# A change to a kernel

A Trainium2 kernel in Tile. Each change is traced through the code before it is run; then its result is given, and at the end why.

## The inputs

From the reference program:

~~~python
D_MODEL = 1024
BATCH = 1
SEQ = 128
DEPTH = 2
DEC_BATCH = 1
DEC_SEQ = 512
PAST_LEN = 128
GRID_W = 64
N_MIXERS = 2
N_A_LAYERS = (DEPTH + 1) // 2
N_B_LAYERS = DEPTH // 2
EXPAND = 2
E_WIDTH = EXPAND * D_MODEL
CHUNK_A = 128
G_A = 8
H_B = 8
D_K = 128
D_V = E_WIDTH // H_B
KW = H_B * D_K
VW = H_B * D_V
CONV_K = 5
CHUNK_B = 64
B_IN_WIDTH = 2 * KW + 2 * VW + 4 * H_B
DEEPNORM_ALPHA = (2.0 * DEPTH) ** 0.25
DEEPNORM_BETA = (8.0 * DEPTH) ** -0.25
LN_EPS = 1e-6
POS_BASE = 10000.0
kernel_name = "hybrid_gmlp_deltanet_diffusion_step"
_first_inputs = setup_inputs
_narrow_inputs = setup_inputs
~~~

The reference program's inputs, by name, type and shape:

~~~text
x_prompt: float32 [1, 128, 1024]
x_sample: float32 [1, 512, 1024]
state_delta: float32 [1, 1, 2, 8, 128, 256]
c: float32 [1, 1024]
c_ctx: float32 [1024]
w_ada: float32 [2, 1024, 3072]
b_ada: float32 [2, 3072]
ln_g: float32 [2, 1024]
ln_b: float32 [2, 1024]
a_w_in: float32 [1, 1024, 6144]
a_ln_g: float32 [1, 2048]
a_ln_b: float32 [1, 2048]
a_w_s: float32 [1, 8, 128, 128]
a_b_s: float32 [1, 8, 128]
a_w_out: float32 [1, 2048, 1024]
b_w_in: float32 [1, 1024, 6176]
b_conv_w: float32 [1, 5, 4096]
b_A_log: float32 [1, 2, 8]
b_dt_bias: float32 [1, 2, 8]
b_norm_g: float32 [1, 256]
b_w_out: float32 [1, 2048, 1024]
~~~

## The kernel

This version passes the check below. Parts that the changes do not touch are left out, as marked.

~~~python
import math
import concourse.bass as bass
import concourse.tile as tile
from concourse import mybir
F32 = mybir.dt.float32
F32R = mybir.dt.float32r
F16 = mybir.dt.float16
AF = mybir.ActivationFunctionType
ALU = mybir.AluOpType
PSUM = bass.MemoryType.PSUM
P = 128
D = 1024
E = 2048
KC = D // P
EC = E // P
NPR = 128
NSA = 512
NT = NPR + NSA
TT = NT // P
HALF = NT // 2
H = 8
DV = 256
CONV = 5
PADN = NT + 2
LN_EPS = 1e-6
ALPHA = (2.0 * 2) ** 0.25
GA = 0.7978845608028654
GB = 0.044715
LV = 7
NPP, NPT, NPX, NPS = 2, 3, 1, 2
# ... lines 31 to 36 stand in the diff
    return ap.bitcast(F32)
def two(ap):
    return ap.rearrange("p (a b) -> p a b", a=2)
# ... lines 40 to 52 stand in the diff
        self.lo_engines = lo_engines
        self.items, self.raw, self.parts, self.size, self.at = [], [], [], [], 0
    def add(self, ap, split=True):
        self.items.append((ap, split))
    def take(self, n=1):
        k, nc = self.k, self.k.nc
        last = min(self.at + self.raws, len(self.items))
        while len(self.raw) < last:
            ap, split = self.items[len(self.raw)]
            size = 1
            for d in ap.shape[1:]:
                size *= d
            w = k.t(self.pool, [P, D], F32, "wraw", bufs=self.raws)
            dst = w[:, 0:size]
            if len(ap.shape) == 3:
                dst = dst.rearrange("p (a b) -> p a b", a=ap.shape[1])
            nc.sync.dma_start(dst, ap)
            self.raw.append(w)
            self.size.append(size)
            self.parts.append(None)
        last = min(self.at + self.his, len(self.raw))
        for i in range(self.at, last):
            if self.items[i][1] and self.parts[i] is None:
                hl = [k.t(self.pool, [P, D], F32R, x, bufs=self.his) for x in ("whi", "wlo")]
                eng = self.lo_engines[i % len(self.lo_engines)]
                m = self.size[i]
                k.split(hl[0][:, 0:m], hl[1][:, 0:m], self.raw[i][:, 0:m], eng)
                self.parts[i] = hl
        out = [self.parts[i] or self.raw[i] for i in range(self.at, self.at + n)]
        self.at += n
        return out[0] if n == 1 else out
class Trunk:
# ... lines 85 to 88 left out
    def name(self, s):
        self.n += 1
        return f"{s}_{self.n}"
    def t(self, pool, shape, dt, tag, bufs=None):
        kw = {} if bufs is None else {"bufs": bufs}
        return pool.tile(shape, dt, tag=tag, name=self.name(tag), **kw)
    def pool(self, name, bufs=1, **kw):
        return self.tc.tile_pool(name=name, bufs=bufs, reuse_waits="tile", **kw)
    def dram(self, shape, name):
        return self.tc.dram_tile(shape, F32, name=self.name(name))
    def split(self, hi, lo, src, e_lo=None):
        self.nc.scalar.copy(hi, src)
        (e_lo or self.nc.vector).tensor_tensor(lo, src, f32(hi), op=ALU.subtract)
    def mm3(self, out, l_hi, l_lo, r_hi, r_lo, start, stop):
        mm = self.nc.tensor.matmul
        mm(out, l_hi, r_hi, start=start, stop=False)
        mm(out, l_lo, r_hi, start=False, stop=False)
        mm(out, l_hi, r_lo, start=False, stop=stop)
    def transpose(self, out, src, ident):
        self.nc.tensor.transpose(out, src, ident)
    def rstd(self, sp, var, eps, n=1):
        nc = self.nc
        ve = self.t(sp, [P, n], F32, f"ve{n}")
        nc.vector.tensor_scalar(ve, var, eps, None, op0=ALU.add)
        r = self.t(sp, [P, n], F32, f"rs{n}")
        nc.gpsimd.tensor_tensor(r, ve, self.mhalf[:, 0:n], op=ALU.pow)
        return r
    def gelu2(self, sp, dst, u, n):
        nc, t = self.nc, self.t
        sq = t(sp, [P, n], F32, f"gsq{n}")
        v = two(sq) if n == NT else sq
# ... lines 120 to 122 left out
        nc.scalar.activation(sq, sq, AF.Tanh, scale=GA)
        nc.vector.scalar_tensor_tensor(dst, v, 1.0, u, op0=ALU.add, op1=ALU.mult)
    def constants(self, cp, keep):
        nc, a, t = self.nc, self.a, self.t
        load = nc.sync.dma_start
        self.cT = t(cp, [P, KC, 2], F32, "cT")
        load(self.cT, a["cT"])
        self.sel2 = t(cp, [P, 2], F32, "sel2")
        load(self.sel2, a["sel2"])
        b_adaT = t(cp, [P, 2, KC, 2], F32, "badaT")
        load(b_adaT, a["b_adaT"])
        self.posr = t(cp, [P, 4, 8], F32, "posr")
        load(self.posr, a["posr"])
        self.posc = t(cp, [P, 4, 64], F32, "posc")
        load(self.posc, a["posc"])
# ... lines 138 to 140 left out
        nc.scalar.activation(th, self.cT, AF.Tanh, scale=0.5)
# ... lines 142 to 149 left out
    def late_constants(self, cp):
        nc, a, t = self.nc, self.a, self.t
        self.ident = t(cp, [P, P], F32, "ident")
        nc.sync.dma_start(self.ident, a["ident"])
        self.gate_d = [self.dram([2, D], "gate") for _ in range(2)]
        self.n1 = [self.dram([P, D], "n1") for _ in range(TT)]
    def mod_block(self, sp, pp):
        nc, t = self.nc, self.t
        ps = t(pp, [P, 512], F32, "pmod")
        wa = self.ws.take(2)
        for i in range(2):
            w = wa[i].rearrange("p (k n) -> p k n", k=4)
            for j in range(4):
                nc.tensor.matmul(ps[32 * j : 32 * j + 32, 0:256], self.sil[:, 4 * i + j, :], w[:, j, :],
                                 start=(i == 0), stop=(i == 1), tile_position=(0, 32 * j))
        m = t(sp, [P, 256], F32, "modsb")
        nc.scalar.copy(m, ps[:, 0:256])
        return m
    def mod_shift_scale(self, sp, pp, layer, kc):
        nc = self.nc
        m = self.mod_block(sp, pp)
        pt = self.t(pp, [P, 512], F32, "pmod")
# ... lines 172 to 176 left out
    def mod_gate(self, sp, pp, layer, blk):
        nc, t = self.nc, self.t
        m = self.mod_block(sp, pp)
        pg = t(pp, [P, 512], F32, "pmod")
        nc.tensor.matmul(pg[0:2, 0:256], self.sel2, m, start=True, stop=True)
        g = t(sp, [2, 256], F32, "grow")
        cols = slice(blk * 256, (blk + 1) * 256)
# ... lines 184 to 199 left out
        for c, sl in ((0, slice(0, NPR)), (1, slice(NPR, NT))):
# ... lines 201 to 203 left out
    def layer_a(self, py):
        tc, nc, a, t, pool = self.tc, self.nc, self.a, self.t, self.pool
        y = t(py, [P, EC, NT], F32, "y")
        with pool("a_v") as pv, pool("a_c") as pc:
            vh = t(pv, [P, TT, E], F32, "vh")
# ... lines 209 to 212 left out
            with (pool("a_pv", 5, space=PSUM) as ppv, pool("a_pm", 2, space=PSUM) as ppm,
# ... lines 214 to 217 left out
                for blk in range(4):
                    pt = [t(ppv, [P, 512], F32, "pacc") for _ in range(TT)]
                    for kc in range(KC):
# ... lines 221 to 224 left out
                        for i in range(TT):
                            sl = slice(i * P, (i + 1) * P)
# ... lines 227 to 237 left out
                    for i in range(TT):
                        dst = vh[:, i, blk * 512 : (blk + 1) * 512]
# ... lines 240 to 261 left out
            with (pool("a_pu", 2, space=PSUM) as ppu, pool("a_px", 1, space=PSUM) as ppx,
                  pool("a_pn", 2, space=PSUM) as ppm, pool("a_su", 2) as ps_):
                adas = [(0, KC + b) for b in range(4)] + [(1, b) for b in range(KC + 4)]
                for c in range(EC):
                    px = t(ppx, [P, 2 * 512], F32, "pmix")
                    pu = [t(ppu, [P, 2, 512], F32, "puz") for _ in range(2)]
                    for s in range(2):
                        w_hi, w_lo = (w.rearrange("p (k n) -> p k n", k=KC) for w in self.ws.take())
                        for n in range(2):
                            for kc in range(KC):
                                sl = slice(n * HALF, (n + 1) * HALF)
# ... lines 273 to 285 left out
                    nc.vector.scalar_tensor_tensor(
                        mx.rearrange("p (a b) -> p a b", a=TT), px[:, 0:NT].rearrange("p (a b) -> p a b", a=TT),
                        glnT[:, c : c + 1], bmap[:, c, None, :].broadcast_to([P, TT, P]), op0=ALU.mult, op1=ALU.add)
# ... lines 289 to 295 left out
    def out_phase(self, layer, get_y, finish):
        nc, a, t, pool = self.nc, self.a, self.t, self.pool
        with (pool("o_pa", 5, space=PSUM) as ppa, pool("o_pt", 3, space=PSUM) as pp,
              pool("o_y", 6) as psy, pool("o_s", 2) as ps_, pool("o_r", 1) as pr):
            rt = [t(pr, [P, D], F32, f"r{i}") for i in range(TT)]
            gates = [t(pr, [P, 2, 512], F32, f"gate{hf}") for hf in range(2)]
# ... lines 302 to 304 left out
            for hf in range(2):
                for c in range(2):
                    nc.sync.dma_start(gates[hf][:, c, :], self.gate_d[layer][c : c + 1, hf * 512 : (hf + 1) * 512]
                                      .broadcast_to([P, 512]))
                pt = [t(ppa, [P, 512], F32, "pacc") for _ in range(TT)]
                def mms(i, kc, ys, w):
                    sl = slice(i * P, (i + 1) * P)
                    self.mm3(pt[i], ys[0][:, sl], ys[1][:, sl], w[0][:, kc % 2, :], w[1][:, kc % 2, :],
# ... lines 313 to 319 left out
                def get(kc):
                    hi = t(psy, [P, NT], F32R, "yhi")
                    lo = t(psy, [P, NT], F32R, "ylo")
                    get_y(kc, hi, lo)
                    return hi, lo
                tail = 0 if hf == 0 else 4
                for kc in range(EC - tail):
                    if kc % 2 == 0:
                        w = [x.rearrange("p (k n) -> p k n", k=2) for x in self.ws.take()]
                    ys = get(kc)
                    for i in range(TT):
                        mms(i, kc, ys, w)
                if tail:
                    w2 = [[x.rearrange("p (k n) -> p k n", k=2) for x in b] for b in self.ws.take(2)]
                    yy = [get(kc) for kc in range(EC - tail, EC)]
                for i in range(TT):
# ... lines 336 to 338 left out
                    if hf == 1:
                        mv = t(ps_, [P, 2], F32, "omv")
                        nc.vector.bn_aggr(mv, stats[:, i])
                        r = self.rstd(ps_, mv[:, 1:2], LN_EPS)
# ... lines 343 to 345 left out
                        nc.scalar.activation(n, rt[i], AF.Identity, scale=r, bias=nm)
                        finish(i, n, pp, ps_)
# ... lines 348 to 359 left out
    def ln_rows(self, pool, layer, tag):
        nc, t = self.nc, self.t
        r = t(pool, [P, 2, D], F32, tag)
        nc.sync.dma_start(r, self.a["ln"][layer : layer + 1].broadcast_to([P, 2, D]))
        return r
    def out_a(self, y):
        nc, a, t = self.nc, self.a, self.t
        def get_y(kc, hi, lo):
            self.split(hi, lo, y[:, kc, :])
# ... lines 369 to 373 left out
        nc.vector.tensor_tensor(gs, st[:, :, 1, :], lnT[:, 0, :, None].broadcast_to([P, KC, 2]), op=ALU.mult)
        nc.vector.tensor_tensor(bs, st[:, :, 1, :], lnT[:, 1, :, None].broadcast_to([P, KC, 2]), op=ALU.mult)
        nc.vector.tensor_tensor(bs, bs, st[:, :, 0, :], op=ALU.add)
        def finish(i, n, pp, sp):
# ... lines 378 to 380 left out
            for q in range(2):
                pt = t(pp, [P, 4, P], F32, "ptr")
                for j in range(4):
                    kc = 4 * q + j
                    self.transpose(pt[:, j, :], n[:, kc * P : (kc + 1) * P], self.ident)
                for j in range(4):
                    kc = 4 * q + j
                    nc.scalar.activation(h[:, kc, :], pt[:, j, :], AF.Identity, scale=gs[:, kc, c : c + 1],
                                         bias=bs[:, kc, c : c + 1])
            sl = slice(i * P, (i + 1) * P)
            self.split(self.hT_hi[:, :, sl], self.hT_lo[:, :, sl], h)
        self.out_phase(0, get_y, finish)
    def layer_b(self):
        tc, nc, a, t, pool = self.tc, self.nc, self.a, self.t, self.pool
        self.ws.lo_engines = [nc.gpsimd]
        self.y_d = [self.dram([P, NT], "yd") for _ in range(EC)]
        self.e_d = [self.dram([P, H, P], "ed") for _ in range(TT)]
        self.kv_d = [self.dram([P, TT, P + DV], "kvd") for _ in range(H)]
        with (pool("b_pp", NPP, space=PSUM) as self.pp, pool("b_pt", NPT, space=PSUM) as self.pt,
              pool("b_px", NPX, space=PSUM) as self.px, pool("b_ps", NPS, space=PSUM) as self.psS, pool("b_c") as bc):
            self.masks = t(bc, [P, 4, P], F32, "masks")
            nc.sync.dma_start(self.masks, a["masks"])
            self.wm = t(bc, [P, LV + 1, 2, P], F16, "wm")
            nc.sync.dma_start(self.wm, a["wm"])
            self.id16 = t(bc, [P, P], F16, "id16")
            nc.scalar.copy(self.id16, self.ident)
            self.convw = t(bc, [P, H, 4, CONV], F32, "convw")
            nc.sync.dma_start(self.convw, a["convw"])
            self.ngT = t(bc, [P, 2], F32, "ngT")
            nc.sync.dma_start(self.ngT, a["ngT"])
            nc.vector.tensor_scalar(self.ngT, self.ngT, 0.5, None, op0=ALU.mult)
            self.scal = t(bc, [P, 6, TT, H], F32, "scal")
            self.neg = t(bc, [P, 2, TT, H], F32, "neg")
            self.beta = t(bc, [P, TT, 2, H], F32, "beta")
            with pool("b_g", 1) as bg, pool("b_g2", 2) as bg2:
                self.gates_b(bg, bg2)
            with pool("b_1", 1) as self.b1, pool("b_2", 2) as self.b2:
                self.xp = [t(self.b1, [P, NT + 6], F32, f"xp{i}") for i in range(2)]
# ... lines 419 to 431 stand in the diff
        w_hi, w_lo = (x[:, 0:256].rearrange("p (k n) -> p k n", k=KC) for x in w)
        abT = t(sp, [32, NT], F32, "abT")
        for n in range(2):
            ps = t(self.pp, [P, 512], F32, "pp")
            for kc in range(KC):
                sl = slice(n * HALF, (n + 1) * HALF)
                self.mm3(ps[0:32, 0:HALF], w_hi[:, kc, :], w_lo[:, kc, :], self.hT_hi[:, kc, sl],
                         self.hT_lo[:, kc, sl], kc == 0, kc == KC - 1)
            nc.scalar.copy(abT[:, n * HALF : (n + 1) * HALF], ps[0:32, 0:HALF])
        pa = t(self.pt, [P, TT, 2, 2 * H], F32, "pt")
        for c in range(TT):
            self.transpose(pa[:, c], abT[:, c * P : (c + 1) * P], self.ident[0:32, 0:32])
        rows = t(sp, [P, 2, 2 * H], F32, "abrow")
        nc.sync.dma_start(rows, a["arow"].broadcast_to([P, 2, 2 * H]))
        bcast = lambda r: r[:, None, :].broadcast_to([P, TT, 2 * H])
        shape = [P, TT, 2 * H]
        x = t(sp, shape, F32, "gx")
        nc.vector.tensor_tensor(x, pa[:, :, 0, :], bcast(rows[:, 1]), op=ALU.add)
        bt = self.beta.rearrange("p c d h -> p c (d h)")
        nc.scalar.activation(bt, pa[:, :, 1, :], AF.Tanh, scale=0.5)
        nc.vector.tensor_scalar(bt, bt, 0.5, 0.5, op0=ALU.mult, op1=ALU.add)
        ax = t(sp, shape, F32, "gax")
        nc.vector.scalar_tensor_tensor(ax, x, -1.0, x, op0=ALU.mult, op1=ALU.max)
        e = t(sp, shape, F32, "ge")
        nc.scalar.activation(e, ax, AF.Exp, scale=-1.0)
        d = t(sp, shape, F32, "gd")
# ... lines 458 to 460 left out
        s2 = t(sp, shape, F32, "gs2")
        nc.vector.tensor_tensor(s2, e, e, op=ALU.mult)
        acc = t(sp, shape, F32, "gacc")
        nc.vector.tensor_scalar(acc, s2, 2.0 / 15.0, 2.0 / 13.0, op0=ALU.mult, op1=ALU.add)
        for k in (11, 9, 7, 5, 3, 1):
            nc.vector.tensor_tensor(acc, acc, s2, op=ALU.mult)
            nc.vector.tensor_scalar(acc, acc, 2.0 / k, None, op0=ALU.add)
        nc.vector.tensor_tensor(acc, acc, e, op=ALU.mult)
        nc.vector.scalar_tensor_tensor(acc, x, 0.0, acc, op0=ALU.max, op1=ALU.add)
        ea = t(sp, [P, 2 * H], F32, "gea")
        nc.scalar.activation(ea, rows[:, 0], AF.Exp)
        g = t(sp, [P, 2, TT, H], F32, "gg")
        nc.vector.tensor_tensor(acc, acc, bcast(ea), op=ALU.mult)
        nc.vector.tensor_scalar(g.rearrange("p d c h -> p c d h"), acc.rearrange("p c (d h) -> p c d h", d=2),
# ... lines 475 to 477 left out
        m = self.masks
        pc = t(self.pt, [P, 6, TT * H], F32, "pt")
        for q, (lhs, dr) in enumerate(((m[:, 2], 0), (m[:, 3], 1), (m[:, 0], 0), (m[:, 1], 1), (ones, 0), (ones, 1))):
            nc.tensor.matmul(pc[:, q, :], lhs, g[:, dr].rearrange("p c h -> p (c h)"), start=True, stop=True)
        nc.scalar.activation(self.scal.rearrange("p q c h -> p q (c h)"), pc, AF.Exp)
        nc.vector.tensor_scalar(self.neg, self.scal[:, 0:2], -1.0, None, op0=ALU.mult)
        mr = t(sp, [P, 2, P], F32R, "gmr")
        nc.scalar.copy(mr, m[:, 0:2])
        ghi = t(sp, [P, 2, TT, H], F32R, "ghi")
        glo = t(sp, [P, 2, TT, H], F32R, "glo")
        self.split(ghi, glo, g)
        for c in range(TT):
            pd = [t(self.pt, [P, 4, P], F32, "pt") for _ in range(2)]
            for dr in range(2):
                for gi, gp in enumerate((ghi, glo)):
                    r = t(sp2, [P, H, P], F32R, "grhs")
                    (nc.gpsimd if gi else nc.vector).tensor_tensor(
                        r, m[:, 2 + dr, None, :].broadcast_to([P, H, P]),
                        f32(gp)[:, dr, c, :, None].broadcast_to([P, H, P]), op=ALU.mult)
                    for q in range(2):
                        nc.tensor.matmul(pd[q], mr[:, dr, :], r[:, 4 * q : 4 * q + 4, :],
                                         start=(dr == 0 and gi == 0), stop=(dr == 1 and gi == 1))
            ex = t(sp2, [P, H, P], F32, "gex")
            for q in range(2):
# ... lines 502 to 609 stand in the diff
            pe.append(x)
            A = t(b1, [P, 2, P], F32, "A")
            for d in range(2):
                nc.vector.scalar_tensor_tensor(A[:, d], g, self.beta[:, c, d, h : h + 1], m[:, 1 - d],
                                               op0=ALU.mult, op1=ALU.mult)
            A16 = t(b1, [P, 2, P], F16, "A16", bufs=5)
            nc.gpsimd.tensor_tensor(A16, A, self.ident[:, None, :].broadcast_to([P, 2, P]), op=ALU.add)
            L16 = t(b1, [P, 2, P], F16, "L16", bufs=5)
# ... lines 618 to 645 stand in the diff
                U[c] = x
            else:
# ... lines 648 to 691 stand in the diff
        def state(d):
            s = t(b1, [P, DV], F32, "S", bufs=3)
            nc.sync.dma_start(s, a["state"][d, h])
            hl = parts("S", 3)
            self.split(*hl, s)
            return s, hl
        def load(c):
            kv = t(b1, [P, P + DV], F32, "kv", bufs=4)
# ... lines 700 to 757 stand in the diff
                    nc.scalar.copy(s2, p2)
                    nc.sync.dma_start(self.o["new_state"][d, h], s2)
# ... lines 760 to 814 stand in the diff
            y = t(self.pyf, [P, NT], F32, "yf")
            nc.sync.dma_start(y, self.y_d[kc])
            self.split(hi, lo, y)
        with self.pool("ob_c") as pc, self.pool("ob_y", 3) as self.pyf:
            self.lnb = self.ln_rows(pc, 0, "lnb0")
            ln1 = self.ln_rows(pc, 1, "lnb1")
            def finish(i, n, pp, sp):
                nc.gpsimd.tensor_tensor(n, n, ln1[:, 0, :], op=ALU.mult)
                nc.vector.tensor_tensor(n, n, ln1[:, 1, :], op=ALU.add)
                dst = self.o["y_prompt"] if i == 0 else self.o["y_sample"][(i - 1) * P : i * P, :]
                nc.sync.dma_start(dst, n)
            self.out_phase(1, get_y, finish)
    def stream(self):
        s, a = self.ws, self.a
        def ada(layer, blk):
            for i in range(2):
                s.add(a["w_ada"][layer, blk, i], split=False)
        for kc in range(KC):
# ... lines 833 to 836 left out
            for kc in range(0, KC, 2):
                s.add(a["w_v"][blk, :, kc : kc + 2, :])
        adas = [(0, KC + b) for b in range(4)] + [(1, b) for b in range(KC + 4)]
        for c in range(EC):
            for i in range(2):
                s.add(a["w_uz"][c, i])
            ada(*adas[c])
        for hf in range(2):
# ... lines 845 to 863 stand in the diff
            with pool("a_y") as py, pool("a_k") as self.ca:
                self.constants(self.ca, self.cp)
                y = self.layer_a(py)
                self.out_a(y)
            if self.dbg == "h":
                nc.sync.dma_start(self.o["dbg"][0], f32(self.hT_hi))
                nc.sync.dma_start(self.o["dbg"][1], f32(self.hT_lo))
                return
# ... lines 872 to 881 left out
def layout(i):
# ... lines 883 to 887 left out
    a["xT"] = c_(x.T.reshape(KC, P, NT))
# ... lines 889 to 897 left out
    ss = w[..., : 2 * D].reshape(2, KC, P, 2, KC, P).transpose(0, 4, 2, 1, 3, 5).reshape(2, KC, P, KC, 256)
    gt = w[..., 2 * D :].reshape(2, KC, P, 4, 256).transpose(0, 3, 2, 1, 4)
    w = np.concatenate([ss, gt], axis=1)
# ... lines 901 to 916 left out
    q, k = (w[:, :, s : s + D].reshape(KC, P, H, 1, P) for s in (0, D))
    v, z = (w[:, :, s : s + E].reshape(KC, P, H, 2, P) for s in (2 * D, 2 * D + E))
    a["w_b"] = c_(np.concatenate([k, q, v, z], axis=3).transpose(2, 3, 1, 0, 4))
    a["w_ab"] = c_(w[:, :, 6144:].transpose(1, 0, 2))
    w = i["b_conv_w"][0]
    q, k = (w[:, s : s + D].reshape(CONV, H, 1, P) for s in (0, D))
    v = w[:, 2 * D :].reshape(CONV, H, 2, P)
    a["convw"] = c_(np.concatenate([k, q, v], axis=2).transpose(3, 1, 2, 0))
    a["arow"] = c_(np.stack([i["b_A_log"][0].reshape(16), i["b_dt_bias"][0].reshape(16)])[None])
    a["ngT"] = c_(i["b_norm_g"][0].reshape(2, P).T)
    a["state"] = c_(i["state_delta"][0, 0])
    p, f = r[:, None], r[None, :]
    a["ident"] = c_((p == f).astype(np.float32))
    a["masks"] = c_(np.stack([p > f, p < f, p <= f, p >= f], axis=1).astype(np.float32))
    wm = []
    for l in range(LV):
# ... lines 933 to 935 left out
        wm.append(np.stack([m, m.T], axis=1))
    wm.append(wm[0][:, ::-1])
    a["wm"] = c_(np.stack(wm, axis=1))
    return a
_OUTS = [("y_prompt", (NPR, D)), ("y_sample", (NSA, D)), ("new_state", (2, H, P, DV))]
def kernel(**inputs):
    import numpy as np
    import concourse.bacc as bacc
    from concourse.bass_utils import run_bass_kernel_spmd
    nc = bacc.Bacc("TRN2", target_bir_lowering=False, num_devices=1)
    arrays, a, o = {}, {}, {}
    for name, v in layout({k: np.asarray(v) for k, v in inputs.items()}).items():
        arrays[f"in_{name}"] = v
        a[name] = nc.dram_tensor(f"in_{name}", v.shape, mybir.dt.from_np(v.dtype), kind="ExternalInput").ap()
    for name, shape in _OUTS:
        o[name] = nc.dram_tensor(f"out_{name}", shape, F32, kind="ExternalOutput").ap()
# ... lines 952 to 954 left out
    return (r["out_y_prompt"].reshape(1, NPR, D), r["out_y_sample"].reshape(1, NSA, D),
            r["out_new_state"].reshape(1, 1, 2, H, P, DV))
~~~

## The check

Each version is built for the chip and then run in the instruction-level simulator with its race detector on. The run must end, and the outputs must be finite and agree with the reference within bounds. A version can fail by a data race, a semaphore race, a deadlock, NaN or inf, wrong values, a read of memory that it has not written, or a refusal by the build. The simulator fills memory that was never written with NaN and refuses most reads of bytes that still belong to an earlier tile. Tile gives a tile its slot at its first write; tiles of one tag take their slots in the order in which the code first writes them, while other ready work may be reordered; a deadlock over slots is found when the kernel is built.

## Change 1, to the kernel above

~~~diff
--- before.py
+++ after.py
@@ -31,6 +31,7 @@
 POOL_TAPS = 0
 ZLAG = 1
 RAWS = 2
+HIS = 2
 KQB, TUB, U16B, OB = 15, 6, 10, 10
 CUBIC = True
 def f32(ap):
@@ -40,13 +41,32 @@
 def tok(c):
     s = 0 if c == 0 else 2 + c * P
     return slice(s, s + P)
-def windows():
-    for w in range(-2, H + ZLAG):
-        yield [(f, w + d, n) for f, d, n in (("scan", 0, 15), ("chunks", 1, 41), ("head", 2, 9), ("head_out", -ZLAG, 6))
-               if 0 <= w + d < H]
+SLOTS = (("z", -1, 4), ("z", -1, 5), ("head", 2, 0), ("head", 2, 1), ("head", 2, 2), ("head", 2, 3))
+PIECES = {"scan": 52, "chunks": 116, "norm_o": 4, "gate_z": 4, "conv": 8, "post_k": 12, "post_q": 7, "post_v": 5}
+def stages():
+    n = len(SLOTS)
+    parts = []
+    for w in range(-2, H + 1):
+        at = lambda d: 0 <= w + d < H
+        add = lambda f, arg, t0, t1, k=None: parts.append((f, arg, k or PIECES[f], w + t0, w + t1))
+        for i, (kind, d, q) in enumerate(SLOTS):
+            if at(d):
+                add("project_" + kind, (w + d, q), i / n, (i + 1) / n, 17)
+                if kind == "head":
+                    add("conv", (w + d, q), (i + 1) / n, (i + 2) / n)
+                    add(("post_k", "post_q", "post_v", "post_v")[q], (w + d, q), (i + 2) / n, (i + 3) / n)
+                else:
+                    add("gate_z", (w + d, q), 2 / n + (q - 4) * 0.5 / n, 2 / n + (q - 3) * 0.5 / n)
+        if at(0):
+            add("scan", (w,), 0.0, 1.0)
+        if at(1):
+            add("chunks", (w + 1,), 0.0, 1.0)
+        if at(-1):
+            add("norm_o", (w - 1,), 0.0, 1 / n)
+    return parts
 def turns(parts):
-    return [(i, k) for _, i, k in sorted(((k + 0.5) / n, i, k) for i, (_, _, n) in enumerate(parts) for k in range(n))]
-PROJECTS = {"head": {0: 0, 2: 1, 4: 2, 6: 3}, "head_out": {1: 4, 3: 5}}
+    return [i for _, i in sorted((f + (k + 0.5) / n * (t - f), i) for i, (_, _, n, f, t) in enumerate(parts)
+                                 for k in range(n))]
 class Stream:
     def __init__(self, k, pool, raws, his, lo_engines):
         self.k, self.pool, self.raws, self.his = k, pool, raws, his
@@ -419,13 +439,18 @@
                 for x in self.xp:
                     nc.gpsimd.memset(x, 0.0)
                 self.nxp = 0
-                self.kq, self.ch, self.oo, self.ssq = {}, {}, {}, {}
-                for parts in windows():
-                    gens = [getattr(self, f)(h) for f, h, n in parts]
-                    for i, k in turns(parts):
-                        next(gens[i], None)
-                    for g in gens:
-                        assert next(g, None) is None
+                self.kq, self.ch, self.oo, self.ssq, self.acc, self.zz, self.f = {}, {}, {}, {}, {}, {}, {}
+                with tc.manual_schedule():
+                    parts = stages()
+                    gens = [getattr(self, f)(*arg) for f, arg, *_ in parts]
+                    count = [0] * len(gens)
+                    for i in turns(parts):
+                        count[i] += next(gens[i], 1) is None
+                    for i, g in enumerate(gens):
+                        count[i] += sum(1 for _ in g)
+                        want = count[i] + 1
+                        if parts[i][2] != want:
+                            print("PIECES", parts[i], want)
     def gates_b(self, sp, sp2):
         nc, a, t = self.nc, self.a, self.t
         w = self.ws.take()
@@ -502,108 +527,124 @@
                 nc.scalar.activation(ex[:, 4 * q : 4 * q + 4, :], pd[q], AF.Exp)
             nc.sync.dma_start(self.e_d[c], ex)
     def project(self, evac):
-        nc, t = self.nc, self.t
         w_hi, w_lo = (x.rearrange("p (k n) -> p k n", k=KC) for x in self.ws.take())
         for n in range(2):
-            ps = t(self.pp, [P, 512], F32, "pp")
+            ps = self.t(self.pp, [P, 512], F32, "pp")
             for kc in range(KC):
                 sl = slice(n * HALF, (n + 1) * HALF)
                 self.mm3(ps[:, 0:HALF], w_hi[:, kc, :], w_lo[:, kc, :], self.hT_hi[:, kc, sl],
                          self.hT_lo[:, kc, sl], kc == 0, kc == KC - 1)
-            evac(n, ps)
-    def conv_chunk(self, h, q):
-        nc, t = self.nc, self.t
+                if kc == KC - 1:
+                    evac(n, ps)
+                yield
+    def project_head(self, h, q):
+        nc = self.nc
         xp = self.xp[self.nxp % 2]
         self.nxp += 1
+        self.acc[h, q] = xp
         def evac(n, ps):
             if n == 0:
                 nc.scalar.copy(xp[:, 2 : 2 + NPR], ps[:, 0:NPR])
                 nc.scalar.copy(xp[:, 4 + NPR : 4 + HALF], ps[:, NPR:HALF])
             else:
                 nc.scalar.copy(xp[:, 4 + HALF : 4 + NT], ps[:, 0:HALF])
-        self.project(evac)
-        acc = t(self.b2, [P, PADN], F32, "cacc")
+        yield from self.project(evac)
+    def conv(self, h, q):
+        nc, t = self.nc, self.t
+        xp = self.acc[h, q]
+        acc = self.acc[h, q] = t(self.b2, [P, PADN], F32, "cacc")
         w = self.convw[:, h, q]
         nc.vector.tensor_scalar(acc, xp[:, 0:PADN], w[:, 0:1], None, op0=ALU.mult)
-        if POOL_TAPS:
-            tap = t(self.b1, [P, PADN], F32, "cth")
-            nc.gpsimd.tensor_scalar(tap, xp[:, 4 : 4 + PADN], w[:, 4:5], 0.0, op0=ALU.mult, op1=ALU.add)
-            nc.gpsimd.tensor_tensor(acc, acc, tap, op=ALU.add)
-        for i in range(1, CONV - POOL_TAPS):
+        yield
+        for i in range(1, CONV):
             nc.vector.scalar_tensor_tensor(acc, xp[:, i : i + PADN], w[:, i : i + 1], acc, op0=ALU.mult, op1=ALU.add)
+            yield
         th = t(self.b1, [P, PADN], F32, "cth")
         nc.scalar.activation(th, acc, AF.Tanh, scale=0.5)
+        yield
         nc.vector.scalar_tensor_tensor(acc, th, 1.0, acc, op0=ALU.add, op1=ALU.mult)
-        return acc
+        yield
     def sumsq(self, src, dst):
         junk = self.t(self.b1, [P, 256], mybir.dt.bfloat16, "junk")
         n = src.shape[-1]
         self.nc.scalar.activation(junk[:, 0:n], src, AF.Square, accum_out=dst)
-    def flip(self, src, use):
-        for c0, n in ((1, TT - 1), (0, 1)):
-            p = self.t(self.px, [P, 4, P], F32, "px")
+    def flip(self, src, c0):
+        p = self.t(self.px, [P, 4, P], F32, "px")
+        n = TT - 1 if c0 else 1
+        for c in range(n):
+            self.transpose(p[:, c, :], src(c0 + c), self.ident)
+        return p[:, 0:n, :]
+    def post_k(self, h, q):
+        nc, t = self.nc, self.t
+        b1, b2 = self.b1, self.b2
+        s = self.acc[h, q]
+        hi, lo = self.kq[h] = [t(b1, [P, TT, 2, P], F32R, x, bufs=3) for x in ("kqh", "kql")]
+        kn = t(b1, [P, TT, P], F32, "kn")
+        for c0 in (1, 0):
+            p = self.flip(lambda c: s[:, tok(c)], c0)
+            n = p.shape[1]
+            yield
+            ss = t(b2, [P, n], F32, f"ssk{n}")
             for c in range(n):
-                self.transpose(p[:, c, :], src(c0 + c), self.ident)
-            use(c0, p[:, 0:n, :])
-    def head(self, h):
-        nc, a, t = self.nc, self.a, self.t
-        b1, b2 = self.b1, self.b2
-        kq = self.kq[h] = [[t(b1, [P, 2, P], F32R, x, bufs=KQB) for x in ("kqh", "kql")] for _ in range(TT)]
-        ssk = t(b2, [P, TT], F32, "ssk")
-        ssq = self.ssq[h] = t(b1, [P, TT], F32, "ssq", bufs=4)
-        s = self.conv_chunk(h, 0)
+                self.sumsq(p[:, c, :], ss[:, c : c + 1])
+            rk = self.rstd(b2, ss, 4.0 * LN_EPS, n)
+            yield
+            nc.vector.tensor_tensor(kn[:, c0 : c0 + n, :], p, rk[:, :, None].broadcast_to([P, n, P]), op=ALU.mult)
+            yield
+        nc.sync.dma_start(self.kv_d[h][:, :, 0:P], kn)
+        for c0 in (1, 0):
+            p = self.flip(lambda c: kn[:, c, :], c0)
+            yield
+            sl = slice(c0, c0 + p.shape[1])
+            nc.scalar.copy(hi[:, sl, 0, :], p)
+            yield
+            nc.vector.tensor_tensor(lo[:, sl, 0, :], p, f32(hi)[:, sl, 0, :], op=ALU.subtract)
+            if c0:
+                yield
+    def post_q(self, h, q):
+        nc, t = self.nc, self.t
+        s = self.acc[h, q]
+        hi, lo = self.kq[h]
+        ssq = self.ssq[h] = t(self.b1, [P, TT], F32, "ssq", bufs=5)
+        s4 = s[:, tok(1).start : tok(4).stop].rearrange("p (c n) -> p c n", c=4)
+        self.split(hi[:, 1:TT, 1, :], lo[:, 1:TT, 1, :], s4, nc.gpsimd)
         yield
-        kn = t(b1, [P, TT, P], F32, "kn")
-        def unit_rows(c0, p):
-            n = p.shape[1]
-            for c in range(n):
-                self.sumsq(p[:, c, :], ssk[:, c0 + c : c0 + c + 1])
-            rk = self.rstd(b2, ssk[:, c0 : c0 + n], 4.0 * LN_EPS, n)
-            for c in range(n):
-                nc.vector.tensor_scalar(kn[:, c0 + c, :], p[:, c, :], rk[:, c : c + 1], None, op0=ALU.mult)
-        def back(c0, p):
-            for c in range(p.shape[1]):
-                hi, lo = kq[c0 + c]
-                nc.scalar.copy(hi[:, 0, :], p[:, c, :])
-                nc.vector.tensor_tensor(lo[:, 0, :], p[:, c, :], f32(hi)[:, 0, :], op=ALU.subtract)
-        self.flip(lambda c: s[:, tok(c)], unit_rows)
-        nc.sync.dma_start(self.kv_d[h][:, :, 0:P], kn)
-        self.flip(lambda c: kn[:, c, :], back)
+        self.split(hi[:, 0, 1, :], lo[:, 0, 1, :], s[:, tok(0)], nc.gpsimd)
         yield
-        s = self.conv_chunk(h, 1)
-        yield
-        for c in range(TT):
-            self.split(kq[c][0][:, 1, :], kq[c][1][:, 1, :], s[:, tok(c)], nc.gpsimd)
-        def squares(c0, p):
+        for c0 in (1, 0):
+            p = self.flip(lambda c: s[:, tok(c)], c0)
+            yield
             for c in range(p.shape[1]):
                 self.sumsq(p[:, c, :], ssq[:, c0 + c : c0 + c + 1])
-        self.flip(lambda c: s[:, tok(c)], squares)
+            yield
+    def post_v(self, h, q):
+        nc, t = self.nc, self.t
+        s = self.acc[h, q]
+        v = t(self.b1, [P, TT, P], F32, "v")
+        for c0 in (1, 0):
+            p = self.flip(lambda c: s[:, tok(c)], c0)
+            yield
+            nc.scalar.mul(v[:, c0 : c0 + p.shape[1], :], p, 0.5)
+            if c0:
+                yield
+        nc.sync.dma_start(self.kv_d[h][:, :, P * (q - 1) : P * q], v)
         yield
-        for q in range(2):
-            s = self.conv_chunk(h, 2 + q)
-            yield
-            v = t(b1, [P, TT, P], F32, "v")
-            def scale(c0, p):
-                nc.scalar.mul(v[:, c0 : c0 + p.shape[1], :], p, 0.5)
-            self.flip(lambda c: s[:, tok(c)], scale)
-            nc.sync.dma_start(self.kv_d[h][:, :, P * (1 + q) : P * (2 + q)], v)
-            yield
     def chunks(self, h):
         nc, a, t = self.nc, self.a, self.t
         b1, b2, pt = self.b1, self.b2, self.pt
         m = self.masks
-        kq = self.kq[h]
+        hi, lo = self.kq[h]
         R = range(TT)
         pe, ai, alo, T, U = [], [], [], [None] * TT, [None] * TT
         half = lambda: t(pt, [P, 2, P], F32, "pt")
         tu = lambda: t(b1, [P, 2, 2, P], F16, "TU", bufs=TUB)
-        for c in R:
+        def decayed(c):
             ex = t(b2, [P, P], F32, "ex")
             nc.sync.dma_start(ex, self.e_d[c][:, h, :])
             pg = half()
-            hi, lo = kq[c]
-            self.mm3(pg, hi[:, 0, :], lo[:, 0, :], hi, lo, True, True)
-            g = t(b2, [P, P], F32, "ge")
+            self.mm3(pg, hi[:, c, 0, :], lo[:, c, 0, :], hi[:, c], lo[:, c], True, True)
+            yield
+            g = t(b1, [P, P], F32, "ge")
             nc.vector.tensor_tensor(g, pg[:, 0], ex, op=ALU.mult)
             x = t(b1, [P, P], F32, "pe", bufs=10)
             nc.vector.tensor_tensor(x, pg[:, 1], ex, op=ALU.mult)
@@ -618,28 +659,32 @@
             nc.gpsimd.tensor_tensor(L16, A, A16, op=ALU.subtract)
             ai.append(A16)
             alo.append(L16)
+            yield
+        def single(c):
             p = half()
             for d in range(2):
-                nc.tensor.matmul(p[:, d], A16[:, d], self.id16, start=True, stop=True)
+                nc.tensor.matmul(p[:, d], ai[c][:, d], self.id16, start=True, stop=True)
             x = tu()
             nc.vector.tensor_tensor(x[:, 0], p, self.wm[:, 0], op=ALU.mult)
-            nc.gpsimd.tensor_tensor(x[:, 1], A16, self.wm[:, LV], op=ALU.mult)
+            nc.gpsimd.tensor_tensor(x[:, 1], ai[c], self.wm[:, LV], op=ALU.mult)
             T[c], U[c] = x[:, 0], x[:, 1]
             yield
-        def level_y(l, c):
+        def level_y(l, c, Y):
             p = half()
             for d in range(2):
                 nc.tensor.matmul(p[:, d], ai[c][:, d], T[c][:, d], start=True, stop=True)
-            y = t(b1, [P, 2, P], F16, "Y", bufs=4)
-            nc.vector.tensor_tensor(y, p, self.wm[:, l], op=ALU.mult)
-            return y
-        def level_tu(l, c, y):
+            yield
+            Y[c] = t(b1, [P, 2, P], F16, "Y", bufs=4)
+            nc.vector.tensor_tensor(Y[c], p, self.wm[:, l], op=ALU.mult)
+        def level_tu(l, c, Y):
+            y = Y[c]
             last = l == LV - 1
             p = t(pt, [P, 2, 2, P], F32, "pt")
             for d in range(2):
                 if not last:
                     nc.tensor.matmul(p[:, 0, d], U[c][:, d], y[:, d], start=True, stop=True)
                 nc.tensor.matmul(p[:, 1, d], y[:, d], U[c][:, d], start=True, stop=True)
+            yield
             if last:
                 x = t(b1, [P, 2, P], F16, "U16", bufs=U16B)
                 nc.scalar.copy(x, p[:, 1])
@@ -648,44 +693,64 @@
                 x = tu()
                 nc.scalar.copy(x, p)
                 T[c], U[c] = x[:, 0], x[:, 1]
-        for l in range(1, LV):
-            Y = [None] * TT
-            for c in range(TT + 1):
-                if c < TT:
-                    Y[c] = level_y(l, c)
-                if c > 0:
-                    level_tu(l, c - 1, Y[c - 1])
-                    yield
-        for c in R:
+        def newton(c):
             p = half()
             for d in range(2):
                 nc.tensor.matmul(p[:, d], U[c][:, d], self.id16, start=True, stop=True)
+            yield
             T[c] = t(b1, [P, 2, P], F16, "T16", bufs=2)
             nc.scalar.copy(T[c], p)
+            yield
             p = half()
             for d in range(2):
                 nc.tensor.matmul(p[:, d], ai[c][:, d], T[c][:, d], start=True, stop=False)
                 nc.tensor.matmul(p[:, d], alo[c][:, d], T[c][:, d], start=False, stop=False)
                 nc.tensor.matmul(p[:, d], self.id16, T[c][:, d], start=False, stop=True)
+            yield
             r = t(b1, [P, 2, P], F16, "R", bufs=2)
             nc.vector.tensor_tensor(r, self.ident[:, None, :].broadcast_to([P, 2, P]), p, op=ALU.subtract)
+            yield
             p = half()
             for d in range(2):
                 nc.tensor.matmul(p[:, d], r[:, d], U[c][:, d], start=True, stop=True)
+            yield
             d1 = t(b1, [P, 2, P], F16, "d1", bufs=2)
             nc.scalar.copy(d1, p)
+            yield
             p = half()
             for d in range(2):
                 nc.tensor.matmul(p[:, d], r[:, d], U[c][:, d], start=True, stop=False)
                 nc.tensor.matmul(p[:, d], r[:, d], d1[:, d], start=False, stop=True)
+            yield
             dl = t(b1, [P, 2, P], F16, "D16", bufs=U16B)
             nc.scalar.copy(dl, p)
             self.ch.setdefault(h, []).append((U[c], dl, pe[c]))
             yield
+        def stagger(gens, lag):
+            gens, live, n = list(gens), [], 0
+            while gens or live:
+                if gens and n % lag == 0:
+                    live.append(gens.pop(0))
+                n += 1
+                for g in list(live):
+                    try:
+                        next(g)
+                        yield
+                    except StopIteration:
+                        live.remove(g)
+        for c in range(TT + 1):
+            for g in ([decayed(c)] if c < TT else []) + ([single(c - 1)] if c else []):
+                yield from g
+        for l in range(1, LV):
+            Y = [None] * TT
+            for c in range(TT + 1):
+                for g in ([level_y(l, c, Y)] if c < TT else []) + ([level_tu(l, c - 1, Y)] if c else []):
+                    yield from g
+        yield from stagger([newton(c) for c in R], 3)
     def scan(self, h):
         nc, a, t = self.nc, self.a, self.t
         b1, b2, psS = self.b1, self.b2, self.psS
-        kq, ch = self.kq[h], self.ch[h]
+        (khi, klo), ch = self.kq[h], self.ch[h]
         o = self.oo[h] = [t(b1, [P, DV], F32, "o", bufs=OB) for _ in range(TT)]
         def parts(tag, bufs, n=DV):
             return [t(b1, [P, n], F32R, tag + x, bufs=bufs) for x in ("h", "l")]
@@ -700,58 +765,67 @@
             nc.sync.dma_start(kv, self.kv_d[h][:, c, :])
             return kv
         seen = [0] * TT
-        def unit(c, d, S, kv):
+        def unit(c, d, kv):
+            S = nxt[d] if c else None
             U, dl, pe = ch[c]
             more = c == 0 or c != (4 if d == 0 else 1)
-            if more:
-                kd = t(b1, [P, P], F32, "kd")
-                nc.gpsimd.tensor_scalar(kd, kv[:, 0:P], self.scal[:, 2 + d, c, h : h + 1], 0.0,
-                                        op0=ALU.mult, op1=ALU.add)
-                kh, kl = parts("kd", 3, P)
-                self.split(kh, kl, kd, nc.gpsimd)
+            lo_sub = lambda dst, src, hi: nc.vector.tensor_tensor(dst, src, f32(hi), op=ALU.subtract)
             ur, dr = parts("u", 3, P)
             nc.gpsimd.tensor_scalar(ur, U[:, d], 1.0, 0.0, op0=ALU.mult, op1=ALU.add)
             nc.gpsimd.tensor_scalar(dr, dl[:, d], 1.0, 0.0, op0=ALU.mult, op1=ALU.add)
-            qf = t(b1, [P, P], F32, "qf")
-            nc.gpsimd.tensor_tensor(qf, pe, self.masks[:, 2 + d], op=ALU.mult)
-            qhi, qlo = parts("q", 3, P)
-            self.split(qhi, qlo, qf, nc.gpsimd)
             v = kv[:, P : P + DV]
+            rh, rl = parts("r", 2)
             if S is not None:
                 s, (sh, sl) = S
                 p = t(psS, [P, 2, DV], F32, "ps")
                 for q in range(2):
-                    self.mm3(p[:, q], kq[c][0][:, q, :], kq[c][1][:, q, :], sh, sl, True, True)
-                rh, rl = parts("r", 2)
-                rf = t(b1, [P, DV], F32, "rf")
+                    self.mm3(p[:, q], khi[:, c, q, :], klo[:, c, q, :], sh, sl, True, True)
+                yield
+                rf = t(b1, [P, DV], F32, "rf", bufs=2)
                 nc.vector.scalar_tensor_tensor(rf, p[:, 0], self.neg[:, d, c, h : h + 1], v, op0=ALU.mult, op1=ALU.add)
-                self.split(rh, rl, rf)
+                yield
+                nc.scalar.copy(rh, rf)
+                yield
+                lo_sub(rl, rf, rh)
                 eg = self.scal[:, d, c, h : h + 1]
                 if not seen[c]:
                     nc.scalar.activation(o[c], p[:, 1], AF.Copy, scale=eg)
                 else:
                     nc.vector.scalar_tensor_tensor(o[c], p[:, 1], eg, o[c], op0=ALU.mult, op1=ALU.add)
             else:
-                rh, rl = parts("r", 2)
-                self.split(rh, rl, v)
+                nc.scalar.copy(rh, v)
+                yield
+                lo_sub(rl, v, rh)
+            qf = t(b1, [P, P], F32, "qf")
+            nc.gpsimd.tensor_tensor(qf, pe, self.masks[:, 2 + d], op=ALU.mult)
+            qhi, qlo = parts("q", 3, P)
+            nc.gpsimd.tensor_scalar(qhi, qf, 1.0, 0.0, op0=ALU.mult, op1=ALU.add)
+            nc.gpsimd.tensor_tensor(qlo, qf, f32(qhi), op=ALU.subtract)
             yield
             p = t(psS, [P, 2, DV], F32, "ps")
             self.mm3(p[:, 0], ur, dr, rh, rl, True, True)
+            if more:
+                kd = t(b1, [P, P], F32, "kd")
+                nc.gpsimd.tensor_scalar(kd, kv[:, 0:P], self.scal[:, 2 + d, c, h : h + 1], 0.0,
+                                        op0=ALU.mult, op1=ALU.add)
+                kh, kl = parts("kd", 3, P)
+                nc.gpsimd.tensor_scalar(kh, kd, 1.0, 0.0, op0=ALU.mult, op1=ALU.add)
+                nc.gpsimd.tensor_tensor(kl, kd, f32(kh), op=ALU.subtract)
+            yield
             vh, vl = parts("vn", 2)
-            vf = t(b1, [P, DV], F32, "vf")
+            vf = t(b1, [P, DV], F32, "vf", bufs=2)
             nc.scalar.activation(vf, p[:, 0], AF.Copy, scale=self.beta[:, c, d, h : h + 1])
-            self.split(vh, vl, vf)
+            yield
+            nc.scalar.copy(vh, vf)
+            yield
+            lo_sub(vl, vf, vh)
             yield
             p2 = None
             if more:
-                p2 = t(psS, [P, DV], F32, "ps")
+                p2 = p[:, 0]
                 self.mm3(p2, kh, kl, vh, vl, True, True)
             self.mm3(p[:, 1], qhi, qlo, vh, vl, True, True)
-            if c == 0 and d == 0:
-                nc.scalar.copy(o[c], p[:, 1])
-            else:
-                nc.vector.tensor_tensor(o[c], o[c], p[:, 1], op=ALU.add)
-            seen[c] += 1
+            yield
             if p2 is not None:
                 s2 = t(b1, [P, DV], F32, "S", bufs=3)
                 if S is None:
@@ -760,55 +834,69 @@
                 else:
                     nc.vector.scalar_tensor_tensor(s2, S[0], self.scal[:, 4 + d, c, h : h + 1], p2,
                                                    op0=ALU.mult, op1=ALU.add)
-                    hl = parts("S", 3)
-                    self.split(*hl, s2)
-                    nxt[d] = (s2, hl)
-            yield
+            if c == 0 and d == 0:
+                nc.scalar.copy(o[c], p[:, 1])
+            else:
+                nc.vector.tensor_tensor(o[c], o[c], p[:, 1], op=ALU.add)
+            seen[c] += 1
+            yield
+            if more and S is not None:
+                hl = parts("S", 3)
+                nc.scalar.copy(hl[0], s2)
+                yield
+                lo_sub(hl[1], s2, hl[0])
+                nxt[d] = (s2, hl)
+        def pair(x, y):
+            live = [x, y]
+            while live:
+                for g in list(live):
+                    if next(g, 0) == 0:
+                        live.remove(g)
+                if live:
+                    yield
         nxt = [state(0), state(1)]
         for s in range(4):
-            g = [unit(1 + s, 0, nxt[0], load(1 + s)), unit(4 - s, 1, nxt[1], load(4 - s))]
-            for _ in range(3):
-                for x in g:
-                    next(x)
-                yield
+            yield from pair(unit(1 + s, 0, load(1 + s)), unit(4 - s, 1, load(4 - s)))
             if s == 1:
                 kv = load(0)
-                g = [unit(0, 0, None, kv), unit(0, 1, None, kv)]
-                for _ in range(3):
-                    for x in g:
-                        next(x)
-                    yield
-    def head_out(self, h):
+                yield from pair(unit(0, 0, kv), unit(0, 1, kv))
+    def norm_o(self, h):
         nc, t = self.nc, self.t
-        b1, b2 = self.b1, self.b2
+        b2 = self.b2
         o, ssq = self.oo[h], self.ssq[h]
         sso = t(b2, [P, TT], F32, "sso")
         for c in range(TT):
             self.sumsq(o[c], sso[:, c : c + 1])
+        yield
         qe = t(b2, [P, TT], F32, "qe")
         e = float(P) * LN_EPS
         nc.vector.tensor_scalar(qe, ssq, e, e * 4.0 * LN_EPS, op0=ALU.mult, op1=ALU.add)
         nc.vector.scalar_tensor_tensor(qe, sso, 1.0 / DV, qe, op0=ALU.mult, op1=ALU.add)
         f = self.rstd(b2, qe, 0.0, TT)
+        yield
         for c in range(TT):
             nc.gpsimd.tensor_scalar(o[c], o[c], f[:, c : c + 1], 0.0, op0=ALU.mult, op1=ALU.add)
         yield
-        for q in range(2):
-            z2 = t(b1, [P, NT], F32, "z2")
-            def evac(n, ps):
-                dst = z2[:, n * HALF : (n + 1) * HALF]
-                nc.scalar.activation(dst, ps[:, 0:HALF], AF.Tanh, scale=0.5)
-                nc.vector.scalar_tensor_tensor(dst, dst, 1.0, ps[:, 0:HALF], op0=ALU.add, op1=ALU.mult)
-            self.project(evac)
-            yield
-            def gate(c0, p):
-                sl = slice(c0 * P, (c0 + p.shape[1]) * P)
-                nc.vector.scalar_tensor_tensor(z2[:, sl], p.rearrange("p c n -> p (c n)"), self.ngT[:, q : q + 1],
-                                               z2[:, sl], op0=ALU.mult, op1=ALU.mult)
-            self.flip(lambda c: o[c][:, q * P : (q + 1) * P], gate)
-            nc.sync.dma_start(self.y_d[2 * h + q], z2)
-            if q == 0:
-                yield
+    def project_z(self, h, q):
+        nc = self.nc
+        z2 = self.zz[h, q] = self.t(self.b1, [P, NT], F32, "z2", bufs=2)
+        def evac(n, ps):
+            dst = z2[:, n * HALF : (n + 1) * HALF]
+            nc.scalar.activation(dst, ps[:, 0:HALF], AF.Tanh, scale=0.5)
+            nc.vector.scalar_tensor_tensor(dst, dst, 1.0, ps[:, 0:HALF], op0=ALU.add, op1=ALU.mult)
+        yield from self.project(evac)
+    def gate_z(self, h, q):
+        nc, t = self.nc, self.t
+        z2, o = self.zz[h, q], self.oo[h]
+        j = q - 4
+        for c0 in (1, 0):
+            p = self.flip(lambda c: o[c][:, j * P : (j + 1) * P], c0)
+            yield
+            sl = slice(c0 * P, (c0 + p.shape[1]) * P)
+            nc.vector.scalar_tensor_tensor(z2[:, sl], p.rearrange("p c n -> p (c n)"), self.ngT[:, j : j + 1],
+                                           z2[:, sl], op0=ALU.mult, op1=ALU.mult)
+        nc.sync.dma_start(self.y_d[2 * h + j], z2)
+        yield
     def out_b(self):
         nc, a, t = self.nc, self.a, self.t
         def get_y(kc, hi, lo):
@@ -845,19 +933,16 @@
             for kc in range(0, EC, 2):
                 s.add(a["a_wo"][hf, :, kc : kc + 2, :])
         s.add(a["w_ab"])
-        for parts in windows():
-            for i, k in turns(parts):
-                f, h, _ = parts[i]
-                q = PROJECTS.get(f, {}).get(k)
-                if q is not None:
-                    s.add(a["w_b"][h, q])
+        for f, arg, *_ in sorted(stages(), key=lambda p: p[3]):
+            if f.startswith("project_"):
+                s.add(a["w_b"][arg])
         for hf in range(2):
             for kc in range(0, EC, 2):
                 s.add(a["b_wo"][hf, :, kc : kc + 2, :])
     def run(self):
         nc, t, pool = self.nc, self.t, self.pool
         with pool("const") as self.cp, pool("w") as pw, pool("hT") as ph:
-            self.ws = Stream(self, pw, RAWS, 2, [nc.vector, nc.vector, nc.gpsimd])
+            self.ws = Stream(self, pw, RAWS, HIS, [nc.vector, nc.vector, nc.gpsimd])
             self.stream()
             self.hT_hi = t(ph, [P, KC, NT], F32R, "hThi")
             self.hT_lo = t(ph, [P, KC, NT], F32R, "hTlo")
~~~

### Trace

1. Hunks, in order.
   - Constants: adds `HIS = 2`, used for the `whi`/`wlo` slots, same value as before.
   - `windows`, `PROJECTS` give way to `SLOTS`, `PIECES`, `stages`, `turns`, which set program order by fractional time.
   - Layer B loop: all generators run inside `tc.manual_schedule()`.
   - `project`, `project_head`, `conv`, `post_*`, `flip`: tags `pp`, `px`, `cacc`, `cth`, `kqh`/`kql` (three tiles of [P, TT, 2, P]), `kn`, `v`, `ssq` (5), `ssk4`/`ssk1`.
   - `chunks`: decayed, single, level and staggered Newton pieces; `ge` moves to `b1`.
   - `scan`: finer units; `rf`, `vf` get 2 slots; `p2` now aliases `p[:, 0]`.
   - `norm_o`, `project_z`, `gate_z`: `z2` gets 2 slots.
   - `stream`: weight order taken from `stages()`.

2. Piece counts: does any generator run past its turns and get drained after the loop? `project` yields 16, so 17. `conv` 1+4+1+1 = 7, so 8. `post_k` 6+3+2 = 11, so 12. `post_q` 2+4 = 6, so 7. `post_v` 4, so 5. `norm_o` 3 and `gate_z` 3, so 4 each.
   Chunks: 5·2+5 = 15, six levels of 10 = 60, Newton 5·8 = 40, total 115, so 116.
   Scan: a unit with state yields 11 (10 when not `more`), a `c == 0` unit 8. `pair` yields the maximum: 11+11+8+11+10 = 51, so 52. Every constant matches; nothing is drained late.

3. Program order across generators for head h: k projects at h-2+2/6, convolves at 3/6, `post_k` at 4/6. `post_q` ends at h-1, where `chunks(h)` starts. The last `post_v` (slot 5) runs at h-2+7/6 to h-2+8/6, before `scan(h)` at h. `chunks(h)` finishes before `self.ch[h]` is read. `norm_o(h)` is at h+1 to h+1+1/6, and `gate_z` from h+1+2/6. The half-piece offset `(k + 0.5) / n` keeps adjoining intervals strictly apart. The last window is 8, giving `z` for head 7. Closed.

4. Weights: project starts are w+i/6 and their intervals are disjoint, so `sorted(stages(), key=lambda p: p[3])` gives the take order. `a["w_b"][arg]` indexes [h, q] with q up to 5; the layout concatenates k, q, v(2), z(2), which is six. A take loads and splits item i+1 into the slot of item i-1, whose matmuls are all earlier. Closed.

5. With a written order, a slot that earlier instructions free is safe. `px` has one slot: does a second `flip` come before the first is evacuated? In a window, `post_v` twice fills 0 to 2/6, `gate_z` twice 2/6 to 3/6, `post_k` 4/6 to 5/6, `post_q` 5/6 to 1. They never interleave, and each reads `p` before its next `flip`. Closed.

6. `cacc` (2): conv i+2 starts at (i+3)/6, where post i has ended. `xp`: project i+2 overwrites after conv i ends at (i+2)/6. `cth`, `kn`, `v` are used serially. `kqh`/`kql` (3): head w+2 is written at w+4/6 while w+1 and w are live; w-1 ended with its scan. `ssq` (5) has at most four live. `o` (10): `gate_z(h)` finishes at h+1.5, before `scan(h+2)` writes. `z2` (2): both gates end by 3/6, before the next window. Closed.

7. `U16`: the last level writes five tiles at pieces 68 to 75 of 116, times 0.59 to 0.65, while `scan` still needs c=1 and c=4 until piece 41 of 52, time 0.80. Would six slots stop it? `U16B` is the third value in `15, 6, 10, 10`, so 10: five old plus five new fit. `pe` has 10 and `D16` 10. `TU` (6): the new tile of `level_tu(c)` comes after the matmul that last reads the old `U[c]`, and five live plus one suffice.

8. Newton stagger, lag 3: rounds look like steps (7, 4, 1). `T16` lives in steps 2–3, `R` in 4–7, `d1` in 6–7: at most two at once, as `bufs=2` allows. `pt` tiles span step pairs 1–2, 3–4, 5–6, 7–8; in round (7, 4, 1) the first two hold two until step 4 evacuates, then the third allocates: at most two of three. Equal lengths keep the `self.ch` appends in c order. Closed.

9. Scan slots: `ps` (2) holds the two units' first tiles, both read out by round 4; the second tiles start in round 5. `u`, `q`, `kdh`/`kdl` have three for two units; `r`, `rf`, `vf`, `vn` have two. `S` (3): the first unit's new state takes the third slot, and its `scalar_tensor_tensor` frees the old one before the second unit's write in that round. For `c == 0`, the first copy and its `new_state` DMA precede the second copy. `nxt[d]` is set in round 12, before the next pair reads it in its first round. Closed.

10. `p2 = p[:, 0]` shares a bank with `p[:, 1]`. The first group's product is read by `vf` before `p2` overwrites it, a write-after-read on one tile. The Trainium skill says `first_mm` clears bits, not data, over the bank. The `p2` group stops before the `p[:, 1]` group starts, so the later clear costs nothing. Closed.

11. Operands: each Vector instruction has one PSUM input at most (`p` with SBUF `rk`, `f32(hi)`, `z2`, `o`, `S[0]`). The Pool instructions read `qf`, `kd`, `U`, `pe`, `o` and other tiles, all SBUF. `s[:, 130:642]` is 512 columns of a 642-wide tile, and the last tap ends at 4+642 = 646 = `NT + 6`. `flip` returns only the written `p[:, 0:n, :]`. Pool writes `qhi` in F32R as it already wrote `ur`; the residual is taken from the stored `qhi`. Closed.

12. Space per partition. `b1`: 5184 xp, 2592 cth, 512 junk, 30720 kq, 2560 kn, 160 ssq, 2560 v, 5120 pe, 1024 A, 5120 A16/L16, 6144 TU, 2048 Y, 10240 U16/D16, 3072 T16/R/d1, 10240 o, 9216 S, 6144 kv, 3072 u, 4096 r, 2048 rf, 3584 qf/q, 3584 kd, 2048 vf, 4096 vn, 5120 z2, 512 ge: 130816. `b2` about 6848, `bc` 8672, `hT` 40960, `w` 24576: 211872 in all. The Trainium skill gives about 208 KiB usable, leaving about 1,000 for `const`, where `ident` takes 512. The other `const` tiles are in lines left out, so the margin is narrow and cannot be closed exactly. Growth is about 4 KiB, with `ge` cut to one slot.

13. Weighing: no order, slot or operand fault is found. The riskiest new access is the single `px` bank shared by `post_*` and `gate_z`, closed by the interval `2 / n + (q - 4) * 0.5 / n`. The remaining doubts are the tight SBUF total and the builder's handling of a written schedule. The forecast is a pass.

Verdict before the run: it passes the check (chance of passing: 80 in 100).

### Result

The version passed the check.

## Why change 1 passed

A near version deadlocked:

~~~text
DeadlockException: Deadlock detected!
Tile ex_847_5256 (needed by I-5257, InstDMACopy from kernel.py::640) is waiting for a slot of tag 'ex' of pool 'b_2' (bufs=2); all of that tag's slots are held by ex_828_5207, ex_838_5232.
Tile px_819_5154 (needed by I-5155, InstMatmult from kernel.py::128) is waiting for a slot of tag 'px' of pool 'b_px' (bufs=1); all of that tag's slots are held by px_812_5106.
If the tiles on a line above must be live at the same time, raise bufs= for their tag or give some of them another tag.
  line 1034, in kernel: with tile.TileContext(nc) as tc:
~~~

From that version to this one (the hunks that bear on the fault; 3 others are left out):

~~~diff
--- before.py
+++ after.py
@@ -43,5 +43,5 @@
     return slice(s, s + P)
 SLOTS = (("z", -1, 4), ("z", -1, 5), ("head", 2, 0), ("head", 2, 1), ("head", 2, 2), ("head", 2, 3))
-PIECES = {"scan": 66, "chunks": 120, "norm_o": 4, "gate_z": 3, "conv": 7, "post_k": 11, "post_q": 6, "post_v": 4}
+PIECES = {"scan": 52, "chunks": 116, "norm_o": 4, "gate_z": 4, "conv": 8, "post_k": 12, "post_q": 7, "post_v": 5}
 def stages():
     n = len(SLOTS)
@@ -444,9 +444,12 @@
                     parts = stages()
                     gens = [getattr(self, f)(*arg) for f, arg, *_ in parts]
+                    count = [0] * len(gens)
                     for i in turns(parts):
-                        next(gens[i], None)
-                    for g, p in zip(gens, parts):
-                        left = sum(1 for _ in g)
-                        assert left == 0, (p, left)
+                        count[i] += next(gens[i], 1) is None
+                    for i, g in enumerate(gens):
+                        count[i] += sum(1 for _ in g)
+                        want = count[i] + 1
+                        if parts[i][2] != want:
+                            print("PIECES", parts[i], want)
     def gates_b(self, sp, sp2):
         nc, a, t = self.nc, self.a, self.t
~~~

The easiest break is a generator's last stretch of code. Under `tc.manual_schedule()` the issue order is the order in which the turns advance the generators. A generator with m yields needs m + 1 calls of `next` to run the code after its last yield.

`post_k` has 6 + 3 + 2 = 11 yields. The pass for `c0 = 0` ends with `nc.vector.tensor_tensor(lo[:, sl, 0, :], p, ...)` and no yield after it, because of `if c0:`. With `"post_k": 12` that read of `p` is issued inside the piece's own interval, before the first `flip` of `post_q`.

The near version had 11, so this subtraction was left to the drain after all turns. `sum(1 for _ in g)` ran it there and still counted 0, so `assert left == 0` saw nothing. Tag `px` has one slot. The message shows `px_819_5154` waiting while `px_812_5106` holds it: `post_q`'s first flip behind `post_k`'s last, since the written order names six tiles between those two flips in window -2 (`ssq`, `cacc`, `wraw`, `whi`, `wlo`, `pp`). The `ex` line likely follows: `decayed` needs the blocked TensorE, and two `ex` tiles stay unread.

The rule, from the settled slot facts and the message, is that in a written order a slot's last reader must not be issued behind work that waits for the next tile that takes that slot.

On a chip. No chip run of this version is shown, and a pass in the simulator leaves that open.

The trace in hindsight. The forecast was right. Step 2 decided it: each count in `PIECES` is the yields plus one, `post_k` "6+3+2 = 11, so 12", and nothing is drained late. Step 5 needs that result, since one late read of `p` would hold the only `px` slot. Recounted: 115 yields in `chunks`, 51 in `scan`, 130816 bytes for `b1`, 211872 in all and about 1,000 left. The result settles the two doubts kept open in step 13 for the build: the unseen `const` tiles fit, and the written schedule is accepted. Step 12 rested on left-out lines for `const`.

To carry over. When generators are advanced a fixed number of times to write a manual schedule, count one call more than the yields wherever code follows the last yield, and check that the last read of a single-slot tile is not left to the final drain.
